# A change to a kernel

A Trainium2 kernel in raw Bass. Each change is traced through the code before it is run; then its result is given, and at the end why.

## The inputs

From the reference program:

~~~python
D_MODEL = 1024
BATCH = 1
SEQ = 256
DEPTH = 2
N_A_LAYERS = DEPTH // 2
N_B_LAYERS = DEPTH - N_A_LAYERS
RMS_EPS = 1e-6
RET_HEADS = D_MODEL // 256
RET_QK_DIM = D_MODEL // RET_HEADS
RET_V_DIM = 2 * D_MODEL // RET_HEADS
RET_IN_WIDTH = 6 * D_MODEL
RET_CHUNK = 128
RET_ROT_BASE = 10000.0
GN_EPS = 1e-6
ATT_HEADS = 16
ATT_HEAD_DIM = D_MODEL // ATT_HEADS
DIL_GROUPS = ((128, 1), (512, 4), (2048, 16))
N_GROUPS = 3
ATT_BLOCK = 128
ROPE_THETA = 500000.0
ROPE_DIMS = ATT_HEAD_DIM // 4
Q_WIDTH = N_GROUPS * ATT_HEADS * ATT_HEAD_DIM
D_FF = 2816
CONV_WIDTH = 3
MEM_LEN = 256
EPS = 1e-6
GLA_HEADS = 4
GLA_DV = 96
GLA_DK = 48
GLA_QK = GLA_HEADS * GLA_DK
GLA_WIDTH = GLA_HEADS * GLA_DV
GLA_GATE_RANK = 16
GLA_TAU = 16.0
GLA_CHUNK = 64
CONV_WIDTH_2 = 256
CONV_K = 3
MLA_HEADS = 6
MLA_NOPE = 64
MLA_ROPE = 32
MLA_V = 64
MLA_Q_RANK = 256
MLA_KV_RANK = 256
MLA_WIDTH = MLA_HEADS * MLA_V
ROPE_BASE = 10000.0
Q_BLOCK = 128
D_MIX = GLA_WIDTH + CONV_WIDTH_2 + MLA_WIDTH
def setup_inputs(seed=0):
    out = dict(first_inputs(seed))
    for name, value in second_inputs(seed + 1).items():
        if name != "x":
            out[name + "_2"] = value
    return out
def setup_inputs(seed=0):
    import zlib
    import numpy as np
    out = dict(_drawn_inputs(seed))
    spreads = {}
    factors = {'kv_norm': 3.264,
     'norm_ffn_post': 2.89,
     'ffn_conv_b': 2.833,
     'norm_mix_2': 4.492,
     'gla_b_gate_2': 44.078,
     'gla_norm_2': 64.0,
     'mla_q_norm_2': 8.0,
     'mla_kv_norm_2': 8.0,
     'norm_xattn_2': 29.041,
     'norm_mem_2': 27.652,
     'norm_final_2': 7.945}
    for name, (base, spread) in spreads.items():
        noise = np.random.default_rng([zlib.crc32(name.encode()), seed]).standard_normal(out[name].shape)
        drawn = base * np.exp(spread * noise) if base else spread * noise
        out[name] = __import__('jax').numpy.asarray(drawn.astype(out[name].dtype))
    for name, factor in factors.items():
        out[name] = (out[name] * factor).astype(out[name].dtype)
    return out
~~~

## The kernel

This version passes the check below. Parts that the changes do not touch are left out, as marked.

~~~python
from contextlib import ExitStack
import numpy as np
import concourse.bass as bass
from concourse import mybir
ALU = mybir.AluOpType
ACT = mybir.ActivationFunctionType
F32 = mybir.dt.float32
F32R = mybir.dt.float32r
I32 = mybir.dt.int32
AX_X = mybir.AxisListType.X
P = 128
SEQ = 256
NT = SEQ // P
D = 1024
KD = D // P
DEPTH = 2
RET_HEADS, RET_QK, RET_V = 4, 256, 512
RET_KT = RET_HEADS * RET_V // P
ATT_HEADS, ATT_HD, GROUPS = 16, 64, ((128, 1), (512, 4), (2048, 16))
NG = len(GROUPS)
ROPE_DIMS = ATT_HD // 4
PAIRS = ATT_HEADS // 2
# ... lines 23 to 25 left out
D_FF = 2816
FF_TILES = D_FF // P
UPS = FF_TILES // 2
ROPE_AT, MEM_AT = 4, UPS - 3
MEM_LEN = 256
GLA_H, GLA_DK, GLA_DV, GLA_C, GLA_RANK, GLA_TAU = 4, 48, 96, 64, 16, 16.0
GQK, GV = GLA_H * GLA_DK, GLA_H * GLA_DV
NCHUNK = SEQ // GLA_C
CONV = 256
MLA_H, NOPE, MROPE, MV = 6, 64, 32, 64
MQK = NOPE + MROPE
MLA_W = MLA_H * MV
RANK = 256
MEM_H, MEM_HD = 4, 128
# ... lines 40 to 66 left out
        cols = np.concatenate([r(ATT_HD) + g * gw + (2 * b + h) * ATT_HD for h in range(2) for g in range(NG)])
# ... lines 68 to 77 left out
        for cols in (part(9, 10), part(0, 1, 3), part(2)):
# ... lines 79 to 83 left out
        for cols in (part(11, 12), part(4), pairs(5, 7), pairs(6, 8)):
# ... lines 85 to 91 left out
    chunks, starts, at = [], [], 0
    for kind, name, layer, cols, ks in weight_blocks():
# ... lines 94 to 99 left out
COLS = {}
# ... lines 101 to 105 left out
    COLS[_name] = _at
    _at += _n
NCOLS = _at
# ... lines 109 to 135 left out
    after = (same & (tok[:, None] > tok[None, :])).astype(f)
# ... lines 137 to 139 left out
def hybrid_stack(nc, x_in, wstream, cols_in, rows_in, gate_in, mem_in, pos_in, ident_in, ret_in, dil_in, sec_in, out):
    chunks, starts, _ = chunk_plan()
# ... lines 142 to 144 left out
    with ctx:
        def sb(name, shape, dt=F32):
            return ctx.enter_context(nc.sbuf_tensor(name, shape, dt))
        def sem(name):
            return ctx.enter_context(nc.semaphore(name))
# ... lines 150 to 154 left out
        ahi = sb("ahi", [P, KD, SEQ], F32R)
        alo = sb("alo", [P, KD, SEQ], F32R)
        bhi = sb("bhi", [P, 2 * KD, SEQ], F32R)
        blo = sb("blo", [P, 2 * KD, SEQ], F32R)
        ident = sb("ident", [P, P])
        cols = sb("cols", [P, NCOLS])
# ... lines 161 to 176 left out
        pair = ctx.enter_context(nc.psum_tensor("pair", [P, 2, 2, 512], F32))
        bank = ctx.enter_context(nc.psum_tensor("bank", [P, 4, 512], F32))
# ... lines 179 to 220 left out
        g_la, g_e, g_E1, g_E2, g_E3 = (cut(7776 + i * 384, NT, GQK) for i in range(5))
# ... lines 222 to 230 left out
        upto, after = tables[:, 384:512], tables[:, 512:640]
# ... lines 232 to 235 left out
        e_v = gain_row[:, :].rearrange("p (t c) -> p t c", t=NT)
# ... lines 237 to 249 left out
        hi_ready, lo_ready, chunk_used = sem("hi_ready"), sem("lo_ready"), sem("chunk_used")
        drained_a = [sem(f"drained_by_act{i}") for i in range(2)]
        drained_v = [sem(f"drained_by_dve{i}") for i in range(2)]
        turned, turned_hi, turned_lo = sem("turned"), sem("turned_hi"), sem("turned_lo")
# ... lines 254 to 257 left out
        rotated = sem("rotated")
        scored, mixed = sem("scored"), sem("mixed")
        masked, z_ready = sem("masked"), sem("z_ready")
        conv_base, conv_done, gelu_done = sem("conv_base"), sem("conv_done"), sem("gelu_done")
        gv_hi, gv_lo = sem("gv_hi"), sem("gv_lo")
        roped, qk_turned, qk_out = sem("roped"), sem("qk_turned"), sem("qk_out")
        max_ready, exp_done, p_turned = sem("max_ready"), sem("exp_done"), sem("p_turned")
        pt_act, pt_dve, head_done = sem("pt_by_act"), sem("pt_by_dve"), sem("head_done")
        p_scaled = sem("p_scaled")
        rope_ready, rope_sin, rope_tab = sem("rope_ready"), sem("rope_sin"), sem("rope_tab")
        pool_init = sem("pool_init")
# ... lines 269 to 274 stand in the diff
        class Walk:
            def __init__(self):
                self.chunk = self.block = 0
# ... lines 278 to 282 left out
            def at(self, what):
                return self.n.get(what, 0)
            def next_block(self, reader):
                p = self.block % 2
                before = dict(self.by[p])
                self.block += 1
                self.by[p][reader] += 1
                return p, self.by[p][reader], before
# ... lines 291 to 313 left out
        def _(pool):
# ... lines 315 to 320 left out
            def rsqrt(done, count, sums, out, scale, signal=rstd_ready):
                n = sums.shape[1]
                pool.wait_ge(done, count)
                pool.tensor_scalar(var_eps[:, 0:n], sums, scale, EPS, ALU.mult, ALU.add).then_inc(rstd_step, 1)
# ... lines 325 to 327 left out
            def rows_rsqrt():
                for t in range(NT):
                    rsqrt(ssq_ready, w.up("ssq"), sq_sum[:, t:t + 1], rstd[:, t:t + 1], 1.0 / D)
# ... lines 331 to 333 left out
            rows_rsqrt()
# ... lines 335 to 340 stand in the diff
            pool.dma_start(tables[:, 0:1536], dil_in).then_inc(tables_in, 16)
            rows_rsqrt()
            rows_rsqrt()
            pool.wait_ge(x_ready, w.up("x", NT))
            load_gain(2)
            rows_rsqrt()
            rows_rsqrt()
            pool.wait_ge(x_ready, w.up("x", NT))
            load_gain(3)
# ... lines 350 to 356 stand in the diff
                for s in (slice(0, MROPE // 2), slice(MROPE // 2, MROPE)):
                    pool.tensor_copy(rope_c[:, :, h, s], tmp16).then_inc(rope_tab, 1)
                    pool.tensor_copy(rope_s[:, :, h, s], turns).then_inc(rope_tab, 1)
            rows_rsqrt()
            for l in range(DEPTH):
                rows_rsqrt()
# ... lines 363 to 389 left out
        def _(pe):
# ... lines 391 to 492 left out
            def mem_turn(l, half):
                p = begin_block("v")
                if half == 0:
                    pe.wait_ge(mem_normed, NT * (l + 1))
                for g in range(2):
                    for i in range(2):
                        k = 4 * half + 2 * g + i
                        for t in range(NT):
                            mm = pe.transpose(pair[:, p, g, (i * NT + t) * P:(i * NT + t + 1) * P],
                                              memx[l][:, t, k * P:(k + 1) * P], ident[:, :])
                    mm.then_inc(mem_turned, 1)
# ... lines 504 to 633 left out
            for b in range(PAIRS):
# ... lines 635 to 646 left out
                tokens("a", bhi, blo, lhs_ready=ready if b == 0 else None, between=steps[0:4])
# ... lines 648 to 653 stand in the diff
            into = summed_in_pairs()
            steps = [lambda: (dil_mix(c - 1, 1), dil_turn(c)), lambda: dil_scores(c, 0), lambda: dil_oturn(c - 1), lambda: dil_pturn(c, 0),
                     lambda: (dil_mix(c, 0), dil_scores(c, 1)), lambda: (dil_pturn(c, 1), dil_mix(c, 1), dil_oturn(c))]
            for i in range(KD // 2):
                pe.wait_ge(o_split, 2 * (i + 1))
                to_model(bhi, blo, (KD + 2 * i, KD + 2 * i + 1), i == 0, i == KD // 2 - 1, into, steps[2 * i:2 * i + 2])
            ffn(1)
            def drained(reader):
                p = (w.block - 1) % 2
                return ({"a": drained_a, "v": drained_v}[reader][p], w.by[p][reader])
            for l in range(DEPTH):
# ... lines 665 to 767 left out
                def mla(g):
                    for step, lag in ((mla_mix, 3), (mla_pturn, 2), (mla_scores, 1), (mla_turn, 0)):
                        if 0 <= g - lag < MLA_H:
                            step(g - lag)
# ... lines 772 to 794 left out
                for i, k in enumerate(range(0, KD, 2)):
                    if i < 3:
                        pe.wait_ge(turned_lo, at + i + 1)
                    else:
                        pe.wait_ge(conv_lo, l + 1)
                    to_model(bhi, blo, MIX_TILES[k:k + 2], k == 0, k == KD - 2, into)
                tokens("a", bhi, blo, k0=KD)
                v_done = drained("a")
                ready = turn_rows()
                features("a", ahi, alo, lhs_ready=ready)
# ... lines 805 to 811 stand in the diff
                def mem_scores(h):
# ... lines 813 to 827 left out
                def mem_mix(h):
# ... lines 829 to 831 left out
                    for m in range(2):
                        mm = pe.matmul(bank[:, 3, 0:SEQ], e_v[:, m, h * MEM_HD:(h + 1) * MEM_HD], e_pt[h % 2][:, m, :],
                                       start=m == 0, stop=m == 1)
                    mm.then_inc(mixed, 1)
# ... lines 836 to 841 stand in the diff
                    mem_mix(h)
# ... lines 843 to 846 left out
                to_model(bhi, blo, (0, 1), True, False, into)
# ... lines 848 to 854 left out
        def _(act):
# ... lines 856 to 862 left out
            def split_hi(c):
                while split[0] <= min(c + RING, NCH - 1):
                    n = split[0]
                    act.wait_ge(w_landed[n % RAW], 16 * (n // RAW + 1))
                    if n >= RING:
                        act.wait_ge(chunk_used, n - RING + 1)
                    act.activation(whi[:, n % RING, 0:width[n]], raw[:, n % RAW, 0:width[n]], ACT.Copy).then_inc(hi_ready, 1)
                    split[0] += 1
            def used(k):
                for _ in range(k):
# ... lines 873 to 878 stand in the diff
                    act.activation(xn[:, t, :], x[:, t, :], ACT.Square, accum_out=sq_sum[:, t:t + 1]).then_inc(ssq_ready, 1)
            def added(t):
                act.wait_ge(x_ready, w.up("x"))
            def post_squares(in_pairs=False):
                for t in range(NT):
                    src = acc[:, t, :].rearrange("p (n c) -> p n c", n=2)
                    if in_pairs:
                        src = pair[:, w.next_block("v")[0], :, :]
# ... lines 887 to 900 left out
            def rows_out(dst, gain):
                for g in range(KD // 2):
                    turn_out(dst, (2 * g, 2 * g + 1), gain, bank[:, g, :])
            def read_block(dst, cs=None, func=ACT.Copy):
                p, n, _ = w.next_block("a")
                wd = 512 if cs is None else cs
                act.activation(dst, pair[:, p, :, 0:wd], func).then_inc(drained_a[p], 1)
# ... lines 908 to 911 left out
            def ret_out(h):
                k0 = 4 * h
                for tiles, b in (((0, 1), 3), ((2, 3), 0)):
                    turn_out([(bhi, k0)], tiles, [COLS["ret_gn_gain"] + k0], bank[:, b, :])
            for h in range(RET_HEADS):
                used(2)
                w.next_block("v")
                used(2)
# ... lines 920 to 934 stand in the diff
                for g in range(2):
                    act.wait_ge(mem_turned, w.up("mem"))
                    for i in range(2):
                        k = 4 * half + 2 * g + i
                        gc = COLS["norm_mem_2"] + l * KD + k
                        ins = act.activation(bhi[:, KD + k, :], pair[:, p, g, i * SEQ:(i + 1) * SEQ], ACT.Copy, scale=cols[:, gc:gc + 1])
                    ins.then_inc(mem_hi, 1)
            def ffn(l):
                row_squares(added)
# ... lines 944 to 950 stand in the diff
                        at = fc + (2 * j + u) * 4
                        act.activation(f_conv[j % 2][:, u, :], pair[:, p, u, 0:SEQ], ACT.Identity,
                                       bias=cols[:, at + 3:at + 4], scale=cols[:, at + 2:at + 3]).then_inc(conv_base, 1)
# ... lines 954 to 957 left out
                    act.activation(bhi[:, k:k + 2, :], f_gv[j % 2], ACT.Copy).then_inc(gv_hi, 1)
# ... lines 959 to 966 left out
                    if l and j == MEM_AT:
                        mem_out(0, 0)
                    if j:
                        used(1)
                    if l and j == MEM_AT:
                        mem_out(0, 1)
# ... lines 973 to 979 stand in the diff
                    act.activation(d_t[:, 2 * r:2 * r + 2, :], bank[:, r, :], ACT.Copy).then_inc(qk_out, 1)
            def dil_exp(b, h):
                n = 2 * b + h
                act.wait_ge(max_ready, n + 1)
                for qt, sl in enumerate((slice(0, 384), slice(384, 1152))):
                    act.activation(d_p[n % 2][:, sl], d_p[n % 2][:, sl], ACT.Exp, bias=nmx[:, qt:qt + 1],
                                   scale=ATT_HD ** -0.5, accum_out=den[:, qt:qt + 1]).then_inc(exp_done, 1)
            def dil_pt(b, h):
                n = 2 * b + h
                act.wait_ge(p_turned, n + 1)
                act.activation(d_pt[n % 2][:, 0:384], bank[:, 0, 0:384], ACT.Copy).then_inc(pt_act, 1)
            for b in range(PAIRS):
# ... lines 992 to 1004 left out
                read_block(d_v[b % 2], PW)
                if b:
                    dil_pt(c, 0)
# ... lines 1008 to 1024 stand in the diff
            def summed(t):
                if t == 1:
                    w.chunk += 1
                p, n, _ = w.next_block("v")
# ... lines 1029 to 1061 stand in the diff
                    kv = pair[:, p, :, 0:3 * P].rearrange("p t (h d) -> p t h d", h=3)
                    for t in range(NT):
                        act.activation(m_k[:, t, 3 * u:3 * u + 3, 0:NOPE], kv[:, t, :, 0:NOPE], ACT.Copy).then_inc(act_step, 1)
                    for t in range(NT):
                        mv_ = m_v[:, t, 3 * u * MV:(3 * u + 3) * MV].rearrange("p (h d) -> p h d", h=3)
                        ins = act.activation(mv_, kv[:, t, :, NOPE:P], ACT.Copy)
                        ins.then_inc(drained_a[p] if t == NT - 1 else act_step, 1)
# ... lines 1069 to 1071 left out
                act.activation(g_E1, b0, ACT.Exp, scale=1.0 / GLA_TAU).then_inc(act_step, 1)
                act.activation(g_E2, b0, ACT.Exp, scale=-1.0 / GLA_TAU).then_inc(act_step, 1)
# ... lines 1074 to 1091 stand in the diff
                        h = g - 2
                        act.wait_ge(p_turned, mla_at(l) + h + 1)
                        act.activation(m_pt[h % 2], bank[:, 2, 0:384], ACT.Copy).then_inc(pt_act, 1)
                    if g < MLA_H:
                        act.wait_ge(qk_turned, 3 * PAIRS + l * MLA_H + g + 1)
                        act.activation(m_t[g % 2][0:MQK, :], bank[0:MQK, 0, :], ACT.Copy).then_inc(qk_out, 1)
                    if 0 <= g - 1 < MLA_H:
                        h = g - 1
                        act.wait_ge(max_ready, mla_at(l) + h + 1)
                        for qt, sl in enumerate((slice(0, P), slice(P, 384))):
                            act.activation(m_p[h % 2][:, sl], m_p[h % 2][:, sl], ACT.Exp, bias=nmx[:, qt:qt + 1],
                                           scale=MQK ** -0.5, accum_out=den[:, qt:qt + 1]).then_inc(exp_done, 1)
                def mix_out(g):
                    tiles, gains = mix_tiles[g]
                    act.wait_ge(turned, w.up("turn"))
                    for i in range(2):
                        ins = act.activation(bhi[:, tiles[i], :], bank[:, g, i * SEQ:(i + 1) * SEQ], ACT.Copy,
                                             scale=1.0 if gains[i] is None else cols[:, gains[i]:gains[i] + 1])
                    ins.then_inc(turned_hi, 1)
# ... lines 1111 to 1140 stand in the diff
                    n = eb_pt(l) + h
# ... lines 1142 to 1144 left out
                    for t in range(NT):
                        act.activation(e_p[h % 2][:, t, :], bank[:, h % 2, t * MEM_LEN:(t + 1) * MEM_LEN], ACT.Exp,
                                       bias=nmx[:, t:t + 1], scale=MEM_HD ** -0.5, accum_out=den[:, t:t + 1]).then_inc(exp_done, 1)
                def mem_pt(h):
                    act.wait_ge(p_turned, eb_pt(l) + h + 1)
                    act.activation(e_pt[h % 2].rearrange("p a b -> p (a b)"), bank[:, 2, :], ACT.Copy).then_inc(pt_act, 1)
                def mem_head(h):
                    act.wait_ge(mixed, mix_base(l) + h + 1)
# ... lines 1153 to 1165 stand in the diff
        def _(dve):
            w = Walk()
            split = [0]
            def split_lo(c):
                while split[0] <= min(c + RING, NCH - 1):
                    n = split[0]
                    dve.wait_ge(hi_ready, n + 1)
                    dve.tensor_tensor(wlo[:, n % RING, 0:width[n]], raw[:, n % RAW, 0:width[n]],
                                      whi[:, n % RING, 0:width[n]].bitcast(F32), ALU.subtract).then_inc(lo_ready, 1)
                    split[0] += 1
            def used(k):
                for _ in range(k):
# ... lines 1178 to 1183 stand in the diff
            def scale_rows():
# ... lines 1185 to 1188 left out
            def low_half(lo, src, hi, gcol):
                if gcol is None:
                    return dve.tensor_tensor(lo, src, hi.bitcast(F32), ALU.subtract)
                return dve.scalar_tensor_tensor(lo, src, cols[:, gcol:gcol + 1], hi.bitcast(F32), ALU.mult, ALU.subtract)
            def turn_out(dst, tiles, gain, src):
                dve.wait_ge(turned_hi, w.up("turn"))
                for i, k in enumerate(tiles):
                    for (hi, lo, k0), gcol in zip(dst, gain):
                        ins = low_half(lo[:, k0 + k, :], src[:, i * SEQ:(i + 1) * SEQ], hi[:, k0 + k, :],
                                       None if gcol is None else gcol + k)
                ins.then_inc(turned_lo, 1)
            def rows_out(dst, gain):
                for g in range(KD // 2):
                    turn_out(dst, (2 * g, 2 * g + 1), gain, bank[:, g, :])
# ... lines 1203 to 1231 left out
            def mem_out(l, half):
                p, n, _ = w.next_block("v")
                for g in range(2):
                    dve.wait_ge(mem_hi, w.up("mem"))
                    for i in range(2):
                        k = 4 * half + 2 * g + i
                        ins = low_half(blo[:, KD + k, :], pair[:, p, g, i * SEQ:(i + 1) * SEQ], bhi[:, KD + k, :], COLS["norm_mem_2"] + l * KD + k)
                ins.then_inc(drained_v[p], 1)
# ... lines 1240 to 1285 left out
            for h in range(RET_HEADS):
# ... lines 1287 to 1295 left out
                p, n, _ = w.next_block("a")
# ... lines 1297 to 1301 left out
            used(1)
# ... lines 1303 to 1309 stand in the diff
                dve.wait_ge(small_in, 32)
# ... lines 1311 to 1326 left out
            def ffn(l):
                scale_rows()
# ... lines 1329 to 1335 stand in the diff
                    at = [fc + (2 * j + u) * 4 for u in range(2)]
                    for u in range(2):
                        dve.wait_ge(conv_base, 2 * (e - 1) + u + 1)
                        step(dve.scalar_tensor_tensor(cv[:, u, 1:SEQ], pair[:, p, u, 0:SEQ - 1], cols[:, at[u] + 1:at[u] + 2],
                                                      cv[:, u, 1:SEQ], ALU.mult, ALU.add))
                        dve.scalar_tensor_tensor(cv[:, u, 2:SEQ], pair[:, p, u, 0:SEQ - 2], cols[:, at[u]:at[u] + 1],
                                                 cv[:, u, 2:SEQ], ALU.mult, ALU.add).then_inc(conv_done, 1)
                    dve.wait_ge(gelu_done, e)
                    dve.tensor_tensor(gv, gl, pair[:, p, :, SEQ:2 * SEQ], ALU.mult).then_inc(drained_v[p], 1)
# ... lines 1345 to 1351 left out
                    if l and j == MEM_AT:
                        mem_out(0, 0)
                    if j:
                        used(1)
                    if l and j == MEM_AT:
                        mem_out(0, 1)
# ... lines 1358 to 1364 stand in the diff
                dve.tensor_tensor(d_rc, v[:, :, 0:ROPE_DIMS], dcos, ALU.mult).then_inc(dve_step, 1)
# ... lines 1366 to 1390 left out
            def dil_pt(b, h):
                n = 2 * b + h
                dve.wait_ge(p_turned, n + 1)
                if n >= 2:
                    dve.wait_ge(mixed, RET_HEADS + n - 1)
                dve.tensor_copy(d_pt[n % 2][:, 384:1152], flat[:, 512:1280]).then_inc(pt_dve, 1)
# ... lines 1397 to 1411 left out
            for b in range(PAIRS):
# ... lines 1413 to 1419 left out
                p, n, _ = w.next_block("a")
# ... lines 1421 to 1427 left out
                w.next_block("a")
                if b:
                    dil_pt(c, 0)
                used(1)
# ... lines 1432 to 1440 stand in the diff
            used(1)
            dil_max(c, 0)
            dil_osplit(c - 1)
            used(1)
# ... lines 1445 to 1451 stand in the diff
            add_post(in_pairs=True)
# ... lines 1453 to 1462 stand in the diff
                for s in range(2):
                    for t in range(NT):
                        i = s * NT + t
# ... lines 1466 to 1476 stand in the diff
                z = bank[:, 3, 0:2 * GQK].rearrange("p (t d) -> p t d", t=NT)
                dve.wait_ge(gla_pe, 7 * l + 2)
# ... lines 1479 to 1484 stand in the diff
                dve.tensor_tensor(g_la, g_la, g_e, ALU.subtract).then_inc(gla_dve, 1)
                used(1)
                p_q.append(w.next_block("a"))
                used(2)
                p_k = [w.next_block("a"), w.next_block("a")]
                dve.wait_ge(gla_act, ga + 4)
                gq, gk = m_gqk[:, :, 0:GQK], m_gqk[:, :, GQK:2 * GQK]
                dve.scalar_tensor_tensor(g_E1, gq, GLA_DK ** -0.5, g_E1, ALU.mult, ALU.mult).then_inc(gla_dve, 1)
                dve.tensor_tensor(g_E2, gk, g_E2, ALU.mult).then_inc(gla_dve, 1)
                dve.tensor_tensor(g_E3, gk, g_E3, ALU.mult).then_inc(gla_dve, 1)
                h2 = MROPE // 2
                dve.wait_ge(rope_tab, 4 * MLA_H)
                for b in p_q:
                    dve.wait_ge(drained_a[b[0]], b[1])
                for t in range(NT):
# ... lines 1500 to 1503 left out
                    dve.tensor_tensor(qs, qr, rope_s[:, t, :, :], ALU.mult).then_inc(dve_step, 1)
# ... lines 1505 to 1515 stand in the diff
                    dve.tensor_tensor(g_A[:, 4 * b:4 * b + 4, :], bank[:, b, :].rearrange("p (a c) -> p a c", a=4),
                                      upto.unsqueeze(1).to_broadcast([P, 4, P]), ALU.mult).then_inc(gla_dve, 1)
                dve.wait_ge(gla_pe, 7 * l + 6)
                K = slice(0, GLA_DK)
                dve.tensor_copy(g_st[K, 0, :], bank[K, 2, 0:GV]).then_inc(gla_dve, 1)
                dve.wait_ge(gla_dve, gd + 9)
                for c, bk in ((1, 3), (2, 0)):
                    for h in range(GLA_H):
                        hs = slice(h * GLA_DV, (h + 1) * GLA_DV)
                        ins = dve.scalar_tensor_tensor(g_st[K, c, hs], g_st[K, c - 1, hs], dec[:, (c - 1) * GLA_H + h:(c - 1) * GLA_H + h + 1],
                                                       bank[K, bk, hs], ALU.mult, ALU.add)
                        if h < GLA_H - 1:
                            ins.then_inc(dve_step, 1)
                        else:
# ... lines 1530 to 1535 stand in the diff
                dve.tensor_tensor(ks, m_kr, rope_s[:, :, 0, :], ALU.mult).then_inc(dve_step, 1)
# ... lines 1537 to 1545 left out
                def gla_norm():
# ... lines 1547 to 1549 left out
                    for t in range(NT):
                        ins = dve.tensor_reduce(sq_sum[:, t * GLA_H:(t + 1) * GLA_H], g_sq[:, t, :].rearrange("p (h d) -> p h d", h=GLA_H), AX_X, ALU.add)
# ... lines 1552 to 1561 left out
                def mla(g):
                    if 0 <= g - 3 < MLA_H:
                        h = g - 3
                        dve.wait_ge(mixed, RET_HEADS + mla_at(l) + h + 1)
                        for t in range(NT):
                            sl = slice(h * MV, (h + 1) * MV)
                            ins = dve.scalar_tensor_tensor(ocat[:, t, GV + h * MV:GV + (h + 1) * MV], bank[:, 3, t * MV:(t + 1) * MV],
                                                           rden[:, t:t + 1], m_sgm[:, t, sl], ALU.mult, ALU.mult)
                            ins.then_inc(head_done if t == NT - 1 else dve_step, 1)
                        dve.wait_ge(dve_step, w.up("step"))
                    if 0 <= g - 2 < MLA_H:
                        dve.wait_ge(exp_done, 2 * (mla_at(l) + g - 1))
                        if g - 3 >= 0:
                            dve.wait_ge(head_done, ATT_HEADS + l * MLA_H + g - 2)
                        step(dve.reciprocal(rden, den))
                    if 0 <= g - 1 < MLA_H:
                        h = g - 1
                        softmax_max(bank[:, 1, :], causal, m_p[h % 2], ((False, 0, slice(0, P), slice(0, P)), (False, 1, slice(P, 384), slice(P, 384))),
                                    MQK ** -0.5, mla_at(l) + h, mla_at(l) + h - 1 if h >= 2 else 0)
                def mix_out(g):
                    tiles, gains = mix_tiles[g]
                    dve.wait_ge(turned_hi, w.up("turn"))
                    for i in range(2):
                        ins = low_half(blo[:, tiles[i], :], bank[:, g, i * SEQ:(i + 1) * SEQ], bhi[:, tiles[i], :], gains[i])
                    ins.then_inc(turned_lo, 1)
# ... lines 1587 to 1620 stand in the diff
                    dve.wait_ge(scored, RET_HEADS + n + 1)
# ... lines 1622 to 1624 left out
                def mem_head(h):
                    dve.wait_ge(gv_hi, w.up("gv"))
                    dve.tensor_tensor(blo[:, h, :], bank[:, 3, 0:SEQ], bhi[:, h, :].bitcast(F32), ALU.subtract).then_inc(gv_lo, 1)
                mem_max(0)
                for h in range(MEM_H):
# ... lines 1630 to 1635 left out
                    for t in range(NT):
# ... lines 1637 to 1646 stand in the diff
                dve.wait_ge(rstd_ready, w.up("rstd"))
                dve.scalar_tensor_tensor(xn[:, t, :], x[:, t, :], rstd[:, t:t + 1], gain_row[:, :], ALU.mult, ALU.mult).then_inc(x_ready, 1)
def kernel(**inputs):
# ... lines 1650 to 1654 left out
    for (name, layer, cs, ks), at in zip(chunks, starts):
# ... lines 1656 to 1663 left out
    cols = np.concatenate([tile(a["kv_norm"]), tile(a["norm_mix_pre"]), tile(a["norm_ffn_pre"]), tile(a["ret_gn_gain"]),
                           tile(a["norm_mix_2"]), tile(a["norm_xattn_2"]), tile(a["norm_mem_2"]), tile(gla),
# ... lines 1666 to 1679 left out
~~~

## The check

Each version is built for the chip and then run in the instruction-level simulator with its race detector on. The run must end, and the outputs must be finite and agree with the reference within bounds. A version can fail by a data race, a semaphore race, a deadlock, NaN or inf, wrong values, a read of memory that it has not written, or a refusal by the build. The simulator fills memory that was never written with NaN and refuses most reads of bytes that still belong to an earlier tile.

## Change 1, to the kernel above

~~~diff
--- before.py
+++ after.py
@@ -269,6 +269,7 @@
         gla_pe, gla_act, gla_dve = sem("gla_pe"), sem("gla_act"), sem("gla_dve")
         conv_act, conv_pool, conv_hi = sem("conv_act"), sem("conv_pool"), sem("conv_hi")
         mem_turned, mem_hi = sem("mem_turned"), sem("mem_hi")
+        q_hi, q_lo = sem("q_hi"), sem("q_lo")
         o_turned, o_split = sem("o_turned"), sem("o_split")
         conv_lo, gate_ready = sem("conv_lo"), sem("gate_ready")
         stored = sem("stored")
@@ -335,6 +336,7 @@
             for _ in range(RET_HEADS):
                 rsqrt(var_ready, w.up("var"), sq_sum[:, 0:NT], rstd[:, 0:NT], 1.0)
             rows_rsqrt()
+            rows_rsqrt()
             pool.wait_ge(x_ready, w.up("x", NT))
             load_gain(1)
             pool.wait_ge(masked, 2 * RET_HEADS)
@@ -350,7 +352,6 @@
             pool.wait_ge(max_ready, ATT_HEADS)
             pool.dma_start(tables[:, 0:656], sec_in).then_inc(tables_in, 16)
             pool.dma_start(memx[0], mem_rows).then_inc(mem_in_sem, 16)
-            rows_rsqrt()
             rsqrt(mem_ssq, NT, mem_sq, mem_rstd, 1.0 / D, mem_rstd_ready)
             pool.wait_ge(rope_sin, 2)
             for h in range(MLA_H):
@@ -648,6 +649,8 @@
                 tokens("a", bhi, blo, between=steps[4:8])
                 p = (w.block - 1) % 2
                 d_vpair[b] = (p, w.by[p]["a"])
+                if b == 0:
+                    pe.wait_ge(q_lo, KD)
                 tokens("a", ahi, alo, between=steps[8:12])
             c = PAIRS - 1
             dil_pturn(c - 1, 1)
@@ -805,7 +808,6 @@
                 q_done = drained("a")
                 if l + 1 < DEPTH:
                     mem_turn(l + 1, 0)
-                    mem_turn(l + 1, 1)
                 pe.wait_ge(*v_done)
                 pe.wait_ge(*q_done)
                 pe.wait_ge(turned_lo, w.at("turn"))
@@ -836,6 +838,8 @@
                     w.up("gv")
                 mem_scores(0)
                 mem_scores(1)
+                if l + 1 < DEPTH:
+                    mem_turn(l + 1, 1)
                 for h in range(2):
                     mem_pturn(h)
                     mem_scores(h + 2)
@@ -873,6 +877,11 @@
                     split_hi(w.chunk)
                     w.chunk += 1
                 act.wait_ge(chunk_used, w.chunk)
+            def passed():
+                w.chunk += 1
+                act.wait_ge(chunk_used, w.chunk)
+            def catch_up():
+                split_hi(w.chunk - 1)
             def row_squares(wait):
                 for t in range(NT):
                     wait(t)
@@ -920,15 +929,18 @@
                 if h >= 2:
                     act.wait_ge(mixed, h - 1)
                 read_block(r_v[h % 2])
-                used(2)
+                used(1)
+                passed()
                 if h >= 2:
                     act.wait_ge(z_ready, h - 1)
                 read_block(r_g[h % 2], func=ACT.Silu)
+                catch_up()
                 if h:
                     ret_out(h - 1)
             used(4)
             ret_out(RET_HEADS - 1)
-            used(RET_KT // 2 - 5)
+            used(RET_KT // 2 - 6)
+            passed()
             post_squares(in_pairs=True)
             def mem_out(l, half):
                 p, n, _ = w.next_block("v")
@@ -944,7 +956,11 @@
                 rows_out([(ahi, 0)], [COLS["norm_ffn_pre"] + l * KD])
                 fc = COLS["ffn_conv"] + l * FF_TILES * 4
                 for j in range(UPS):
-                    used(2)
+                    used(1)
+                    if j < UPS - 1:
+                        used(1)
+                    else:
+                        passed()
                     p, n, _ = w.next_block("v")
                     e = w.up("ff")
                     for u in range(2):
@@ -973,7 +989,10 @@
                 post_squares()
             ffn(0)
             row_squares(added)
-            rows_out([(bhi, 0), (ahi, 0)], [COLS["kv_norm"], COLS["norm_mix_pre"] + KD])
+            rows_out([(bhi, 0)], [COLS["kv_norm"]])
+            for k in range(KD):
+                act.activation(ahi[:, k, :], bank[:, k // 2, (k % 2) * SEQ:(k % 2 + 1) * SEQ], ACT.Copy,
+                               scale=cols[:, COLS["norm_mix_pre"] + KD + k:COLS["norm_mix_pre"] + KD + k + 1]).then_inc(q_hi, 1)
             def qk_copy(b):
                 for r in range(3):
                     act.wait_ge(qk_turned, 3 * b + r + 1)
@@ -1008,17 +1027,19 @@
                 used(1)
                 if b:
                     dil_exp(c, 1)
-                used(1)
+                passed()
                 read_block(d_q, PW)
+                if b == PAIRS - 1:
+                    dil_pt(b - 1, 1)
+                catch_up()
             c = PAIRS - 1
-            dil_pt(c - 1, 1)
             qk_copy(c)
             used(1)
             dil_exp(c, 0)
             used(1)
             dil_pt(c, 0)
             dil_exp(c, 1)
-            used(1)
+            passed()
             dil_pt(c, 1)
             post_squares(in_pairs=True)
             ffn(1)
@@ -1029,33 +1050,45 @@
                 act.wait_ge(drained_v[p], n)
             for l in range(DEPTH):
                 row_squares(added if l == 0 else summed)
-                used(2)
+                used(1)
+                passed()
                 p, n, _ = w.next_block("a")
+                rows_out([(ahi, 0)], [COLS["norm_mix_2"] + l * KD])
                 act.activation(e_kT.rearrange("p (a b) m -> p a (b m)", a=2), pair[:, p, :, :], ACT.Copy).then_inc(drained_a[p], 1)
-                rows_out([(ahi, 0)], [COLS["norm_mix_2"] + l * KD])
-                used(2)
+                catch_up()
+                used(1)
+                passed()
                 p, n, _ = w.next_block("v")
                 for s in range(2):
                     for t in range(NT):
                         i = s * NT + t
                         sl = slice(s * RANK, (s + 1) * RANK)
                         act.activation(m_cn[:, t, sl], pair[:, p, t, sl], ACT.Square, accum_out=sq_sum[:, i:i + 1]).then_inc(ssq_ready, 1)
-                used(2)
+                catch_up()
+                used(1)
+                passed()
                 read_block(m_gqk, 400)
                 turn_out([(bhi, 0)], (0, 1), [COLS["mla_q_norm_2"] + l * 2], bank[:, 0, :])
                 turn_out([(bhi, 5)], (0, 1), [COLS["mla_kv_norm_2"] + l * 2], bank[:, 1, :])
-                used(1)
+                catch_up()
+                passed()
                 act.wait_ge(gla_pe, 7 * l + 1)
                 act.activation(g_lr[0:GLA_RANK, :], bank[0:GLA_RANK, 2, 0:SEQ], ACT.Copy).then_inc(gla_act, 1)
-                used(1)
+                catch_up()
+                passed()
                 read_block(m_gv, GV)
-                act.wait_ge(gla_dve, 14 * l + 1)
-                act.activation(g_e, g_e, ACT.Exp, scale=-1.0).then_inc(gla_act, 1)
-                act.wait_ge(gla_act, 7 * l + 2)
-                act.activation(g_e, g_e, ACT.Ln, bias=1.0).then_inc(gla_act, 1)
+                catch_up()
                 for u in range(2):
-                    used(1)
+                    passed()
                     read_block(m_q[:, :, 3 * u:3 * u + 3, :].rearrange("p t h d -> p t (h d)"), 3 * MQK)
+                    if u == 0:
+                        act.wait_ge(gla_dve, 14 * l + 1)
+                        act.activation(g_e, g_e, ACT.Exp, scale=-1.0).then_inc(gla_act, 1)
+                        catch_up()
+                    else:
+                        act.wait_ge(gla_act, 7 * l + 2)
+                        act.activation(g_e, g_e, ACT.Ln, bias=1.0).then_inc(gla_act, 1)
+                        catch_up()
                 for u in range(2):
                     used(1)
                     p, n, _ = w.next_block("a")
@@ -1074,18 +1107,21 @@
                 act.activation(g_E3, b1, ACT.Exp, scale=1.0 / GLA_TAU).then_inc(gla_act, 1)
                 act.activation(dec[:, 0:GLA_H], bank[0:GLA_DK, 3, 0:GLA_H], ACT.Exp, scale=1.0 / GLA_TAU).then_inc(act_step, 1)
                 act.activation(dec[:, GLA_H:], bank[0:GLA_DK, 2, 0:GLA_H], ACT.Exp, scale=1.0 / GLA_TAU).then_inc(gla_act, 1)
-                used(1)
+                passed()
                 act.wait_ge(gla_pe, 7 * l + 4)
                 act.activation(g_qT[0:GLA_DK].rearrange("p h s -> p (h s)"),
                                bank[0:GLA_DK, 0:2, :].rearrange("p a b -> p (a b)"), ACT.Copy).then_inc(gla_act, 1)
-                used(1)
+                catch_up()
+                passed()
                 p, n, _ = w.next_block("a")
                 act.activation(m_kr, pair[:, p, :, 0:MROPE], ACT.Copy).then_inc(act_step, 1)
                 act.activation(m_sgm, pair[:, p, :, MROPE:MROPE + MLA_W], ACT.Silu).then_inc(drained_a[p], 1)
-                used(1)
+                catch_up()
+                passed()
                 act.wait_ge(gla_pe, 7 * l + 7)
                 act.activation(ocat[:, :, 0:GV], bank[:, 1:3, 0:GV], ACT.Copy).then_inc(gla_act, 1)
-                used(1)
+                catch_up()
+                passed()
                 read_block(m_sgg, GV, ACT.Silu)
                 def mla(g):
                     if 0 <= g - 2 < MLA_H:
@@ -1111,30 +1147,38 @@
                 gcol = COLS["gla_norm_2"] + l * 3
                 mix_tiles = (((0, 1), (gcol, gcol + 1)), ((2, 5), (gcol + 2, None)), ((6, 7), (None, None)))
                 mla(0)
+                catch_up()
                 for g in range(1, 9, 2):
                     mla(g)
                     if g == 7:
                         mix_out(0)
-                    used(1)
+                    passed()
+                    mla(g + 1)
                     if g == 3:
                         p, n, _ = w.next_block("v")
                         act.activation(c_c, pair[:, p, :, 0:SEQ], ACT.Copy).then_inc(conv_act, 1)
-                    mla(g + 1)
+                    if g < 7:
+                        catch_up()
                 p, n, _ = w.next_block("a")
                 act.activation(c_b, pair[:, p, :, 0:SEQ], ACT.Copy).then_inc(act_step, 1)
                 act.activation(c_g, pair[:, p, :, SEQ:2 * SEQ], ACT.Copy).then_inc(drained_a[p], 1)
                 mix_out(1)
                 mix_out(2)
+                catch_up()
                 act.wait_ge(drained_a[p], n)
                 act.activation(c_g, c_g, ACT.Silu).then_inc(gate_ready, 1)
                 act.wait_ge(conv_pool, CONV_STEPS * (l + 1))
                 act.activation(bhi[:, 3:5, :], c_o, ACT.Copy).then_inc(conv_hi, 1)
                 used(KD // 2 - 1)
                 row_squares(summed)
-                used(2)
-                read_block(e_v)
+                used(1)
+                passed()
+                p, n, _ = w.next_block("a")
                 rows_out([(ahi, 0)], [COLS["norm_xattn_2"] + l * KD])
-                used(2)
+                act.activation(e_v, pair[:, p, :, :], ACT.Copy).then_inc(drained_a[p], 1)
+                catch_up()
+                used(1)
+                passed()
                 p, n, _ = w.next_block("a")
                 act.activation(e_qT.rearrange("p (a b) m -> p a (b m)", a=2), pair[:, p, :, :], ACT.Copy).then_inc(drained_a[p], 1)
                 def mem_exp(h):
@@ -1153,13 +1197,14 @@
                     act.activation(bhi[:, h, :], bank[:, 3, 0:SEQ], ACT.Copy).then_inc(gv_hi, 1)
                 mem_exp(0)
                 mem_exp(1)
+                catch_up()
                 for h in range(MEM_H):
+                    if l + 1 < DEPTH and h < 2:
+                        mem_out(l + 1, h)
                     mem_pt(h)
                     mem_head(h)
                     if h + 2 < MEM_H:
                         mem_exp(h + 2)
-                        if l + 1 < DEPTH:
-                            mem_out(l + 1, h)
                 used(1)
             row_squares(summed)
         @block.vector
@@ -1178,6 +1223,11 @@
                     split_lo(w.chunk)
                     w.chunk += 1
                 dve.wait_ge(chunk_used, w.chunk)
+            def passed():
+                w.chunk += 1
+                dve.wait_ge(chunk_used, w.chunk)
+            def catch_up():
+                split_lo(w.chunk - 1)
             def step(ins):
                 ins.then_inc(dve_step, 1)
                 dve.wait_ge(dve_step, w.up("step"))
@@ -1303,7 +1353,8 @@
             ret_norm(RET_HEADS - 1, g_at[RET_HEADS - 1])
             used(2)
             ret_out(RET_HEADS - 1)
-            used(RET_KT // 2 - 5)
+            used(RET_KT // 2 - 6)
+            passed()
             add_post(in_pairs=True)
             def rope_angles():
                 dve.wait_ge(tables_in, 32)
@@ -1329,7 +1380,11 @@
                 rows_out([(ahi, alo, 0)], [COLS["norm_ffn_pre"] + l * KD])
                 fc = COLS["ffn_conv"] + l * FF_TILES * 4
                 for j in range(UPS):
-                    used(2)
+                    used(1)
+                    if j < UPS - 1:
+                        used(1)
+                    else:
+                        passed()
                     p, n, _ = w.next_block("v")
                     e = w.up("ff")
                     cv, gl, gv = f_conv[j % 2], f_gelu[j % 2], f_gv[j % 2]
@@ -1358,7 +1413,11 @@
                 add_post()
             ffn(0)
             scale_rows()
-            rows_out([(bhi, blo, 0), (ahi, alo, 0)], [COLS["kv_norm"], COLS["norm_mix_pre"] + KD])
+            rows_out([(bhi, blo, 0)], [COLS["kv_norm"]])
+            for k in range(KD):
+                dve.wait_ge(q_hi, k + 1)
+                low_half(alo[:, k, :], bank[:, k // 2, (k % 2) * SEQ:(k % 2 + 1) * SEQ], ahi[:, k, :],
+                         COLS["norm_mix_pre"] + KD + k).then_inc(q_lo, 1)
             def rope(buf, p, n):
                 v = buf.rearrange("p t (i d) -> p (t i) d", d=ATT_HD)
                 dve.wait_ge(drained_a[p], n)
@@ -1432,9 +1491,10 @@
                 if b:
                     dil_out(c, 0)
                     dil_max(c, 1)
-                used(1)
+                passed()
                 p, n, _ = w.next_block("a")
                 rope(d_q, p, n)
+                catch_up()
             c = PAIRS - 1
             dil_pt(c - 1, 1)
             dil_out(c - 1, 1)
@@ -1445,7 +1505,7 @@
             dil_pt(c, 0)
             dil_out(c, 0)
             dil_max(c, 1)
-            used(1)
+            passed()
             dil_pt(c, 1)
             dil_out(c, 1)
             dil_osplit(c)
@@ -1453,10 +1513,13 @@
             ffn(1)
             for l in range(DEPTH):
                 scale_rows()
-                used(2)
+                used(1)
+                passed()
                 w.next_block("a")
                 rows_out([(ahi, alo, 0)], [COLS["norm_mix_2"] + l * KD])
-                used(2)
+                catch_up()
+                used(1)
+                passed()
                 p, n, _ = w.next_block("v")
                 w.up("ssq", 2 * NT)
                 dve.wait_ge(rstd_ready, w.up("rstd"))
@@ -1466,11 +1529,15 @@
                         sl = slice(s * RANK, (s + 1) * RANK)
                         ins = dve.tensor_scalar(m_cn[:, t, sl], pair[:, p, t, sl], rstd[:, i:i + 1], None, ALU.mult)
                 ins.then_inc(drained_v[p], 1)
-                used(2)
+                catch_up()
+                used(1)
+                passed()
                 w.next_block("a")
                 turn_out([(bhi, blo, 0)], (0, 1), [COLS["mla_q_norm_2"] + l * 2], bank[:, 0, :])
                 turn_out([(bhi, blo, 5)], (0, 1), [COLS["mla_kv_norm_2"] + l * 2], bank[:, 1, :])
-                used(2)
+                catch_up()
+                used(1)
+                passed()
                 w.next_block("a")
                 gd = 14 * l
                 ga = 7 * l
@@ -1479,6 +1546,7 @@
                 step(dve.tensor_scalar(g_la, z, 0.0, None, ALU.min))
                 dve.scalar_tensor_tensor(g_e.rearrange("p t d -> p (t d)"), g_la.rearrange("p t d -> p (t d)"), -2.0,
                                          bank[:, 3, 0:2 * GQK], ALU.mult, ALU.add).then_inc(gla_dve, 1)
+                catch_up()
                 used(1)
                 p_q = [w.next_block("a")]
                 dve.wait_ge(gla_act, ga + 3)
@@ -1505,11 +1573,12 @@
                     dve.wait_ge(dve_step, w.up("step", 2))
                     step(dve.tensor_tensor(qr[:, :, 0:h2], qc[:, :, 0:h2], qs[:, :, h2:], ALU.subtract))
                     dve.tensor_tensor(qr[:, :, h2:], qc[:, :, h2:], qs[:, :, 0:h2], ALU.add).then_inc(roped, 1)
-                used(1)
+                passed()
                 dve.wait_ge(gla_pe, 7 * l + 4)
                 dve.tensor_copy(g_kT[0:GLA_DK].rearrange("p h s -> p (h s)"),
                                 bank[0:GLA_DK, 2:4, :].rearrange("p a b -> p (a b)")).then_inc(gla_dve, 1)
-                used(1)
+                catch_up()
+                passed()
                 p_kr = w.next_block("a")
                 dve.wait_ge(gla_pe, 7 * l + 5)
                 for b in range(2):
@@ -1530,6 +1599,7 @@
                             ins.then_inc(gla_dve, 1)
                     dve.wait_ge(dve_step, w.up("step", GLA_H - 1))
                     dve.wait_ge(gla_dve, gd + 9 + c)
+                catch_up()
                 dve.wait_ge(drained_a[p_kr[0]], p_kr[1])
                 kc, ks = m_t[0][:, 0:64].rearrange("p (t d) -> p t d", t=NT), m_t[0][:, 64:128].rearrange("p (t d) -> p t d", t=NT)
                 dve.tensor_tensor(kc, m_kr, rope_c[:, :, 0, :], ALU.mult).then_inc(dve_step, 1)
@@ -1587,34 +1657,42 @@
                 gcol = COLS["gla_norm_2"] + l * 3
                 mix_tiles = (((0, 1), (gcol, gcol + 1)), ((2, 5), (gcol + 2, None)), ((6, 7), (None, None)))
                 gla_norm()
-                mla(0)
                 for g in range(1, 9, 2):
                     mla(g)
                     if g == 1:
                         gla_gate()
                     if g == 7:
                         mix_out(0)
-                    used(1)
+                    passed()
+                    if g != 3:
+                        mla(g + 1)
                     if g == 3:
                         p, n, _ = w.next_block("v")
                         dve.wait_ge(conv_act, l + 1)
                         dve.tensor_tensor(c_u, c_c, pair[:, p, :, SEQ:2 * SEQ], ALU.mult).then_inc(drained_v[p], 1)
-                    mla(g + 1)
+                        mla(g + 1)
+                    if g < 7:
+                        catch_up()
                 w.next_block("a")
                 mix_out(1)
                 mix_out(2)
+                catch_up()
                 dve.wait_ge(conv_hi, l + 1)
                 dve.tensor_tensor(blo[:, 3:5, :], c_o, bhi[:, 3:5, :].bitcast(F32), ALU.subtract).then_inc(conv_lo, 1)
-                used(KD // 2 - 1)
+                used(KD // 2 - 2)
+                passed()
                 add_product()
                 scale_rows()
-                used(2)
+                used(1)
+                passed()
                 w.next_block("a")
                 rows_out([(ahi, alo, 0)], [COLS["norm_xattn_2"] + l * KD])
+                catch_up()
                 if l + 1 < DEPTH:
                     dve.wait_ge(mem_in_sem, 16 * (l + 2))
                     mem_scale(l + 1)
-                used(2)
+                used(1)
+                passed()
                 w.next_block("a")
                 def mem_max(h):
                     n = eb_pt(l) + h
@@ -1637,10 +1715,12 @@
                         dve.tensor_scalar(e_p[h % 2][:, t, :], e_p[h % 2][:, t, :], rden[:, t:t + 1], None, ALU.mult).then_inc(p_scaled, 1)
                     if h:
                         mem_head(h - 1)
-                    if l + 1 < DEPTH and 1 <= h <= 2:
-                        mem_out(l + 1, h - 1)
+                    if l + 1 < DEPTH and h < 2:
+                        mem_out(l + 1, h)
+                    if h == 0:
+                        catch_up()
                 mem_head(MEM_H - 1)
-                used(1)
+                passed()
                 add_product()
             dve.wait_ge(gain_in, 16 * w.up("gain"))
             for t in range(NT):
~~~

### Trace

1. The hunks, in order.
- Semaphores `q_hi`, `q_lo` are added.
- Pool: one `rows_rsqrt()` is added before the wait and `load_gain(1)`; one is removed after the `memx[0]` load.
- PE: `pe.wait_ge(q_lo, KD)` is added before `tokens("a", ahi, alo, ...)` at b == 0; `mem_turn(l + 1, 1)` moves behind `mem_scores(1)` (`pair`, `mem_turned`).
- ACT: `passed`, `catch_up` are added; many `used` calls are split (`chunk_used`, `hi_ready`, `whi`).
- ACT: the `ahi` half of `rows_out` becomes 8 copies from `bank[:, 0..3]` on `q_hi`; `dil_pt(7 - 1, 1)` moves into the loop.
- ACT second stack: `rows_out` moves ahead of the `e_kT` and `e_v` copies; Exp and Ln of `g_e` move into the u loop; `mla(g + 1)` moves ahead of the `c_c` copy; `mem_out` moves ahead of `mem_pt`.
- DVE: same helpers and splits (`lo_ready`, `wlo`); 8 `low_half` calls on `q_lo`; `mla(0)` is removed; `mem_out(l + 1, h)` moves one trip earlier.

2. Pool count. One call is added and one removed, so the total of `w.up("ssq")` and of `rstd_ready` increments is unchanged. The number before each later point is not unchanged. Each `rows_rsqrt` waits for `ssq_ready` values NT at a time, as `rsqrt(ssq_ready, w.up("ssq"), ...)` shows.

3. Norms against calls, passing version. After the four `var` calls the pool issues, in order: R1, wait x, `load_gain(1)`, table load, R2, R3, wait x, `load_gain(2)`, R4, R5, wait x, `load_gain(3)`, table and `memx[0]` loads, R6, `mem_ssq` rsqrt, rope tables, R7. ACT squares in order: S1 `post_squares(in_pairs=True)` after retention, S2 `row_squares(added)` in `ffn(0)`, S3 `post_squares()` ending `ffn(0)`, S4 `row_squares(added)` before attention, S5 `post_squares` after attention, S6 and S7 in `ffn(1)`. R1 to R7 match S1 to S7. Before each pool wait the counts fit: x value 2 follows `add_post` on R1, x value 4 follows `add_post` on R3, x value 6 follows `add_post` on R5.

4. The same list after the change: R1, R2, wait x 2, `load_gain(1)`, table load, R3, R4, wait x 4, `load_gain(2)`, R5, R6, wait x 6, `load_gain(3)`, loads, `mem_ssq` rsqrt, rope tables, R7. Question: does any R now wait on something the pool issues later? R2 needs S2, which does `added(t)`, `act.wait_ge(x_ready, w.up("x"))`, values 1 and 2; these come from the first `add_post`, which needs R1 and gain 0. No cycle there. R3 needs S3, after the matmuls of `ffn(0)`, and follows `load_gain(1)`. R4 needs S4, which needs the second `add_post`, which needs R3 and gain 1, both issued earlier. R5 needs S5 after attention; the `dil_in` table load precedes R3. R6 needs S6, after the third `add_post` on R5 and gain 2, both earlier. The first suspicion, a shifted gain load causing a cycle, closes.

5. Gain overwrite and later pool work. `load_gain(1)`, `load_gain(2)` and `load_gain(3)` each still follow `pool.wait_ge(x_ready, ...)` with the same value, so `gain_row` is reloaded there only after the `add_post` that read it; these loads come later than before, never earlier. `pool.wait_ge(masked, 2 * RET_HEADS)` and `pool.wait_ge(max_ready, ATT_HEADS)` still precede the table loads. The `memx[0]` load now follows R6, and the `mem_ssq` rsqrt still follows R6, so ACT's S6 precedes it in both versions. The lines that increment `mem_ssq` are left out. `sq_sum` and `rstd` are handled call by call in the same sequence, so the move only shifts R calls ahead of DMA issue.

6. Chunk counts. Retention loop: 2+2+1+1 = 6, as before. `used(8 - 6)` plus `passed()` is 3, equal to `8 - 5`. The top of the ffn loop's body consumes 2 per j, also at j = 10. Every other split keeps its sum, including DVE `used(KD // 2 - 2)` plus `passed()` = 3. Can `passed` starve PE? After `used` at chunk c−1, chunks up to c−1+RING are split; `passed` waits for chunk c to be consumed, which needs only RING ≥ 1. With the split deferred, PE may need chunk c+1, present when RING ≥ 2. Two `passed` calls without a split between them do not occur: ACT places `catch_up()` between them, and where it is skipped at g = 7, or before `post_squares`, a `catch_up` or `used` comes next. `catch_up` waits `chunk_used ≥ n − RING + 1 = w.chunk`, already met. The value of RING is left out.

7. New `q_hi` copies. ACT reads `bank[:, k // 2]`, k = 0..7, banks 0,0,1,1,2,2,3,3, directly after `rows_out([(bhi, 0)], ...)`. DVE reads the same banks in its `rows_out`: group g after `turned_hi`, reading bank g. In the passing code ACT leaves bank g before incrementing `turned_hi`. Now ACT returns to bank 0 at k = 0 with no wait on `turned_lo`. DVE's group 0 read of bank 0 is released by ACT's group 0 increment and nothing orders it against ACT's second read; likewise bank 3: DVE group 3 starts after ACT's last `turned_hi`, while ACT's k = 6, 7 carry no wait. The Trainium skill, PSUM — Partial Sum Buffer, states that ScalarE and VectorE reads of one bank and quadrant collide, reads against reads included.

8. Inside the new loops. DVE at k = 0 waits `q_hi ≥ 1` and reads `bank[:, 0, 0:256]`. ACT at k = 1 reads `bank[:, 0, 256:512]`, all 128 partitions, with no wait on `q_lo`. The same holds for k = 2/3 in bank 1, 4/5 in bank 2, 6/7 in bank 3. Disjoint columns of one bank still collide by the same page. The per-tile signal replaces the per-bank signal of `turn_out`, so these pairs are unordered on every schedule.

9. Bank reuse by PE. PE waits `q_lo ≥ 8` only before the third `tokens` of b = 0. The `steps[0:8]` at b = 0 are left out; the first two `tokens` write `pair`, not `bank`. The `ahi`, `alo` read is covered by that wait, since `q_lo` 8 follows `q_hi` 8.

10. `mem_turn(l + 1, 1)`. Block order on PE stays q block, half 0, half 1. ACT at h = 0 runs `mem_out(1, 0)`, at h = 1 `mem_out(1, 1)`, whose turn PE issues before `mem_pturn(0)`. Its `begin_block("v")` needs the q block drained, which ACT does before `mem_exp(0)`. DVE's `mem_out(1, h)` waits on `mem_hi`, which ACT gives after `mem_exp(1)` or `mem_head(0)`; `mem_exp(1)` depends on `mem_max(1)`, in lines 1630 to 1635, left out.

11. DVE `mla(0)`: g−3, g−2, g−1 are all negative, so it issued nothing and took no wait with it. The Exp and Ln keep their waits `gla_dve ≥ 14l+1` and `gla_act ≥ 7l+2`, and the increment order on `gla_act` is the same. At g = 3 ACT runs `mla(4)` then the `c_c` copy; `mla(4)` needs `max_ready` for head 3, which DVE gives in its `mla(4)`, and DVE at g = 3 first does `dve.wait_ge(conv_act, l + 1)`. ACT `mla(4)`: h = g−1 = 3 waits `max_ready ≥ mla_at + 4`. DVE increments it for h = 3 in `mla(4)`, after the `conv_act` wait, and `conv_act` comes only after ACT's `mla(4)`. This assumes `softmax_max`, left out, increments once per head, as the waits imply. That is a cycle, certain on every schedule.

12. Weighing. The cycle of step 11 lies in the second stack, layer 0. The same-bank ACT and DVE reads of steps 7 and 8 come earlier, before attention, and are unordered, but they are reads against reads, flagged only if the detector counts those as bank conflicts. The cycle holds regardless of that. The forecast is a hang at `conv_act` and `max_ready`, with an earlier bank conflict as the rival.

Verdict before the run: it deadlocks (chance of passing: 4 in 100).

### Result

The version failed with a data race.

~~~text
PsumBankConflict: PSUM bank conflict (core 0): Activation READ(bank) and the earlier DVE READ(bank) both use PSUM bank 4, partitions 0-31, and nothing orders them: the earlier instruction is DVE instruction #245 and engine Activation is only synchronized with DVE instructions through #243.
Prior Instruction I-11330 : DVE TensorScalarPtr out=[dt.float32r@blo_set+256:[[4096, 128], [1, 256]]] in=[dt.float32@bank_set+256:[[2048, 128], [1, 256]], dt.float32@cols_set+1:[[306, 128], [1, 1]], dt.float32@bhi_set+256:[[4096, 128], [1, 256]]] op0=AluOpType.mult reverse0=False op1=AluOpType.subtract reverse1=False apply_transpose=False is_tensor_scalar_addr=False is_scalar_tensor_tensor=True is_tensor_tensor_scan=False negate_second_output=False  update:S[turned_lo]++1
Current Instruction I-9645 : ACT Activation out=[dt.float32r@ahi_set:[[2048, 128], [1, 256]]] in=[dt.float32@bank_set:[[2048, 128], [1, 256]], 0, dt.float32@cols_set+16:[[306, 128], [1, 1]], 0] func=ActivationFunctionType.Copy  update:S[q_hi]++1
~~~

## Trying a fix

Step 7 found it: ACT's first `q_hi` copy, I-9645, returns to bank 0 with no order against the `turned_lo` read of DVE, I-11330 (PSUM bank 4). Step 8's per-tile `q_hi` wait leaves the same gap, and step 11's `conv_act` cycle waits behind; all three are mended.

~~~diff
--- before.py
+++ after.py
@@ -992,4 +992,5 @@
             rows_out([(bhi, 0)], [COLS["kv_norm"]])
             for k in range(KD):
+                act.wait_ge(turned_lo, w.at("turn") - KD // 2 + k // 2 + 1)
                 act.activation(ahi[:, k, :], bank[:, k // 2, (k % 2) * SEQ:(k % 2 + 1) * SEQ], ACT.Copy,
                                scale=cols[:, COLS["norm_mix_pre"] + KD + k:COLS["norm_mix_pre"] + KD + k + 1]).then_inc(q_hi, 1)
@@ -1154,8 +1155,8 @@
                         mix_out(0)
                     passed()
-                    mla(g + 1)
                     if g == 3:
                         p, n, _ = w.next_block("v")
                         act.activation(c_c, pair[:, p, :, 0:SEQ], ACT.Copy).then_inc(conv_act, 1)
+                    mla(g + 1)
                     if g < 7:
                         catch_up()
@@ -1416,5 +1417,5 @@
             rows_out([(bhi, blo, 0)], [COLS["kv_norm"]])
             for k in range(KD):
-                dve.wait_ge(q_hi, k + 1)
+                dve.wait_ge(q_hi, 2 * (k // 2) + 2)
                 low_half(alo[:, k, :], bank[:, k // 2, (k % 2) * SEQ:(k % 2 + 1) * SEQ], ahi[:, k, :],
                          COLS["norm_mix_pre"] + KD + k).then_inc(q_lo, 1)
~~~

Each bank now passes from DVE's `kv_norm` read to both ACT copies by `turned_lo`, then to DVE's second reads by an even `q_hi` count. DVE's first pass needs none of the second, so no cycle arises. The `c_c` copy again precedes `mla(4)` on both engines. The count rests on `w.at("turn")` matching `turned_lo`, as PE's own wait does. What remains open is the deferred splits and moved waits against left-out PE lines. Chance of passing: 74 in 100.

The patched version passed the check.

The run confirms the three edits together, in the simulator and not on a chip; neither the `conv_act` edit nor the `turned_lo` match with `w.at("turn")` was tested alone. The patch cures the fault. It gives up the per-tile handover of `q_hi` and, at g == 3, ACT's `mla(4)` ahead of the `c_c` copy. The wait at odd k repeats the one at even k and orders nothing more.

## Why change 1 failed

The rule that decides the case is the one step 7 cites from the Trainium skill, PSUM — Partial Sum Buffer: ScalarE and VectorE must not use one bank and quadrant at once, reads and disjoint columns included. Before the change, the `ahi` copies sat inside `rows_out`, likely ahead of the `turned_hi` increment that DVE waits on; ACT's `turn_out` is left out.

On a chip, overlapping reads raise `PSUM_COLLISION` and can return wrong data; whether these overlap in time is not run.

The trace in hindsight. Step 7 found the reported pair; step 12 ranked it wrongly: "they are reads against reads, flagged only if the detector counts those as bank conflicts." Step 7 had already cited the skill's rule that such reads collide. The printed ACT loop has no wait before k = 0, so the missing order holds on every schedule. It comes before attention, ahead of the second stack, and should have ranked first.

The cycle of step 11 between `conv_act` and `max_ready` follows from the printed waits if `softmax_max` increments once per head, but no run showed it, since the race stopped the version earlier. The patched version moves ACT's `mla(g + 1)` back behind the `c_c` copy that increments `conv_act`, which removes that cycle; this edit does not touch the reported bank conflict.

Step 10 omits that ACT also runs `mem_exp(2)` before `mem_out(1, 1)`. Step 9's claim that `tokens` writes only `pair` rests on lines left out.

To carry over. When a change adds a second pass over PSUM banks that ScalarE and VectorE both read, check for each bank and quadrant that an engine's return is ordered after the other's last read there; a signal that covers only one column range does not order the reads of the bank's other columns. An unordered pair of reads by the two engines in one bank and quadrant is a fault in itself and ranks ahead of a hang that lies later in the program.
